# A change to a kernel

A Trainium2 kernel in raw Bass. Each change is traced through the code before it is run; then its result is given, and at the end why.

## The inputs

From the reference program:

~~~python
D_MODEL = 1024
BATCH = 1
SEQ = 512
DEPTH = 2
N_MIXERS = 2
PLE_DIM = 256
CONV_DIM = D_MODEL
CONV_WIDTH = 31
HEAD_DIM = 64
HEADS_PER_GROUP = 8
DILATION_GROUPS = ((128, 1), (512, 4), (2048, 16))
N_GROUPS = len(DILATION_GROUPS)
QKV_DIM = N_GROUPS * HEADS_PER_GROUP * HEAD_DIM
ATTN_OUT_DIM = HEADS_PER_GROUP * HEAD_DIM
BLOCK = 128
ROPE_THETA = 500000.0
ROT_DIM = HEAD_DIM // 4
EPS = 1e-6
NEG_INF = -1e30
N_CONV_LAYERS = (DEPTH + 1) // 2
N_ATTN_LAYERS = DEPTH // 2
OUT_SCALE = (2.0 * DEPTH) ** -0.5
PLE_SCALE = 0.5
DEPTH_2 = 1
CHUNK = 64
ATT_HEADS = 8
ATT_KV_HEADS = 2
ATT_HEAD_DIM = 64
IDX_HEADS = 8
IDX_HEAD_DIM = 64
TOPK_MAX = 256
Q_BLOCK = 128
MLSTM_HEADS = 4
MLSTM_QK_DIM = 64
MLSTM_V_DIM = 128
CONV_WIDTH_2 = 4
MIX_A = ATT_HEADS * ATT_HEAD_DIM
MIX_B = MLSTM_HEADS * MLSTM_V_DIM
D_FF = 2816
D_IN = sum(SPLIT_WIDTHS)
_drawn_inputs = setup_inputs
def setup_inputs(seed=0):
    out = dict(first_inputs(seed))
    for name, value in second_inputs(seed + 1).items():
        if name != "x":
            out[name + "_2"] = value
    return out
def setup_inputs(seed=0):
    import zlib
    import numpy as np
    out = dict(_drawn_inputs(seed))
    spreads = {}
    factors = {'norm_g': 7.191,
     'conv_dw_b': 5.406,
     'conv_ln_g': 8.0,
     'conv_ln_b': 8.0,
     'attn_q_norm': 8.0,
     'attn_k_norm': 8.0,
     'ple_norm_g': 33.731,
     'ffn1_norm_2': 5.276,
     'mix_norm_2': 3.849,
     'q_norm_2': 94.389,
     'k_norm_2': 92.637,
     'idx_k_norm_2': 112.232,
     'conv_b_2': 28.871,
     'b_i_2': 200.0,
     'b_f_2': 39.472,
     'm_head_norm_2': 64.0,
     'ffn2_norm_2': 23.702}
    for name, (base, spread) in spreads.items():
        noise = np.random.default_rng([zlib.crc32(name.encode()), seed]).standard_normal(out[name].shape)
        drawn = base * np.exp(spread * noise) if base else spread * noise
        out[name] = __import__('jax').numpy.asarray(drawn.astype(out[name].dtype))
    for name, factor in factors.items():
        out[name] = (out[name] * factor).astype(out[name].dtype)
    return out
~~~

## The kernel

This version passes the check below. Parts that the changes do not touch are left out, as marked.

~~~python
from collections import defaultdict
from contextlib import ExitStack, contextmanager
import numpy as np
import concourse.bass as bass
from concourse import mybir
P = 128
S = 512
D = 1024
KC = D // P
RING = 4
AHEAD = 2
EPS = 1e-6
NEG = -1e30
TAKEN = -3e38
CONV_W = 31
D_FF = 2816
FF = D_FF // P
HEAD = 64
GROUPS = 3
TOPK = 128
MH = 4
NQ = S // P
# ... lines 23 to 41 left out
TILES = (34, 4, 8, 8, 40, 4, 8, 2 * FF, 24, 24, 12, 12, 8, 2 * FF, 24)
# ... lines 43 to 49 stand in the diff
DIAG = (1, 1, 1, 2, 1, 1, 1, 2)
# ... lines 51 to 57 left out
    def at(self, sem, off=0):
        v = self.n.get(sem, 0) + off
        if self.i is not None and self.rate.get(sem, 0):
            if v <= 0 and not isinstance(sem, str):
                raise ValueError(f"a wait in a loop against {v}: {sem.name}")
            return self.i * self.rate[sem] + v
        return v
    def up(self, sem, by=1):
        self.n[sem] = self.n.get(sem, 0) + by
        return self.at(sem)
    @contextmanager
    def repeat(self, eng, times, rates):
        before = dict(self.n)
# ... lines 71 to 82 left out
SUM_SLOT = {t + 1: n for n, t in enumerate(QK_TILES)}
# ... lines 84 to 93 stand in the diff
    with ctx:
        def sb(name, shape, dt=F32):
            return ctx.enter_context(nc.sbuf_tensor(name, shape, dt))
        def sem(name):
            return ctx.enter_context(nc.semaphore(name))
        X = sb("X", [P, KC, S])
# ... lines 100 to 106 left out
        sq = sb("sq", [P, 2, S])
# ... lines 108 to 110 left out
        rs = sb("rs", [P, S])
        rx = sb("rx", [P, S])
        ps = ctx.enter_context(nc.psum_tensor("ps", [P, 8, S], F32))
        def const(name, n=P):
            return con[:, CONSTS[name]:CONSTS[name] + n]
        def col(name, j=0, n=1):
            return par[:, PARAMS[name] + j:PARAMS[name] + j + n]
        ident = const("ident")
        ones = const("ones")
        head_ones = const("head_ones")
        def scope(*specs):
            with ExitStack() as s:
                return [s.enter_context(nc.sbuf_tensor(n, sh, dt)) for n, sh, dt in specs]
        with ExitStack() as s_first:
            ex, at_C, at_S = [s_first.enter_context(nc.sbuf_tensor(n, [P, S], F32)) for n in ("ex", "at_C", "at_S")]
# ... lines 126 to 144 left out
        with ExitStack() as s_mix:
            def keep(n, sh, dt):
# ... lines 147 to 154 stand in the diff
                    ("ml_EB", [P, S]), ("ml_cT", [P, NQ, 4]))]
                ml_sm, ml_g = scope(("ml_sm", [P, S], F32), ("ml_g", [4, 4, S], F32))
                ml_NM, ml_NMd, ml_E = scope(("ml_NM", [P, S], F32), ("ml_NMd", [P, NQ, P], F32),
# ... lines 158 to 172 stand in the diff
        read_out = sem("read_out")
# ... lines 174 to 176 left out
        gated = sem("gated")
        sq_done = sem("sq_done")
        sq_used = sem("sq_used")
        r0_done = sem("r0_done")
# ... lines 181 to 190 left out
        rs_done = sem("rs_done")
        tmp_done = sem("tmp_done")
        split_hi = sem("split_hi")
        split_lo = sem("split_lo")
        act_out = sem("act_out")
        dve_out = sem("dve_out")
        pe_out = sem("pe_out")
        pool_out = sem("pool_out")
        rot_done = sem("rot_done")
        n_done = sem("n_done")
# ... lines 201 to 207 left out
        v_turned = sem("v_turned")
        v_copied = sem("v_copied")
        small_turned = sem("small_turned")
        small_copied = sem("small_copied")
# ... lines 212 to 220 left out
        qk_copied = sem("qk_copied")
# ... lines 222 to 230 left out
        followed = {}
# ... lines 232 to 235 left out
                if v and s not in (tile_done, read_out, "prep", "tile") and s not in landed:
# ... lines 237 to 245 left out
        def dsa_chunk(m):
# ... lines 247 to 254 stand in the diff
        V0 = GROUPS * 4
        def attention_over(k, chunk=(), unit=()):
            for kind, sems in (("chunk", chunk), ("unit", unit)):
                for s in sems:
                    k.n[s] = k.n.get(s, 0) + TIMES[kind]
        def bank_of(tile):
            return tile % 4
# ... lines 262 to 302 left out
        def _(act):
            k = Counts()
            k.up(x_summed)
            def link(instr):
                instr.then_inc(act_chain, 1)
                act.wait_ge(act_chain, k.up(act_chain))
            def copy(out_ap, in_ap):
                return act.activation(out_ap, in_ap, ACT.Copy)
            def prep():
                n = k.n.get("prep", 0)
                s = n % RING
                act.wait_ge(landed[s], k.up(landed[s], 16))
                if n >= RING:
                    act.wait_ge(tile_done, k.at("prep", 1 - RING))
                copy(w_hi[:, s, :], w_raw[:, s, :]).then_inc(hi_done, 1)
                k.up("prep")
            def prep_rates(tiles, **more):
                return {"prep": tiles, **{landed[s]: 4 * tiles for s in range(RING)}}
            def square(src):
                n = k.n.get(sq_done, 0)
                if n >= 2:
                    act.wait_ge(sq_used, k.at(sq_done, -1))
                act.activation(sq[:, n % 2, :], src, ACT.Square).then_inc(sq_done, 1)
                k.up(sq_done)
            def logs():
                act.preload_act_table_set("natural_log_exp_and_others")
            def guess(bank, scale, made=None, times=1):
                made = x_totalled if made is None else made
                act.wait_ge(made, k.up(made, times))
                if k.n.get(r0_done, 0):
                    act.wait_ge(rs_done, k.at(r0_done))
                link(act.activation(r0[:, :], ps[:, bank, :], ACT.Ln, bias=col("eps"), scale=scale))
                act.activation(r0[:, :], r0[:, :], ACT.Exp, scale=-0.5).then_inc(r0_done, 1)
                k.up(r0_done)
# ... lines 337 to 365 left out
            def ple(hi, gain):
# ... lines 367 to 369 left out
                for u in range(KC):
                    if u:
                        prep()
                    k.up(tile_done)
                    act.wait_ge(read_out, k.up(read_out))
# ... lines 375 to 381 stand in the diff
                    for _ in range(parts):
# ... lines 383 to 388 stand in the diff
                with k.repeat(act, FF // 2, {scaled: 2, tmp_done: 2, gated: 2, split_hi: 2, **prep_rates(4)}) as i:
                    for j in range(2):
                        prep()
                        act.wait_ge(scaled, k.up(scaled))
                        act.activation(sq[:, j, :], sq[:, j, :], ACT.Silu).then_inc(gated, 1)
# ... lines 394 to 555 left out
            begin(k, 7)
# ... lines 557 to 563 stand in the diff
            for t in range(13):
                if t == 2:
                    act.wait_ge(small_turned, 1)
                    act.activation(IW[:, :, :], ps[:, 4, :].rearrange("p (b r) -> p b r", r=P)[:, :, 0:8],
                                   ACT.Copy, scale=(HEAD ** -0.5) * (8 ** -0.5)).then_inc(small_copied, 1)
# ... lines 569 to 572 left out
                    act.activation(ml_m[:, 0, :], ml_m[:, 0, :], ACT.Ln, bias=1.0).then_inc(logs_done, 1)
                if 0 <= t - 2 < MH:
                    act.wait_ge(conv_done, t - 1)
                    act.activation(ml_U[:, t - 2, :], ml_h[:, :], ACT.Silu).then_inc(xc_done, 1)
                if 0 <= t - 4 < MH:
                    h = t - 4
# ... lines 579 to 600 stand in the diff
                if phase == 1 and h < MH:
# ... lines 602 to 606 left out
                    for b in range(NQ):
                        at = key_block(b)
                        last = act.activation(ml_E[:, at.start:at.start + P], ml_NMd[:, b, :], ACT.Exp,
                                              bias=ml_cT[:, b, h:h + 1])
                        if b < NQ - 1:
                            last = act.activation(ml_E[:, at.start + P:at.stop], ml_NM[:, P * (b + 1):S], ACT.Exp,
                                                  bias=ml_cT[:, b, h:h + 1])
                        last.then_inc(decay_done, 1)
                if s_ - 1 in HEAD_SUMS:
                    kind, _ = HEAD_SUMS[s_ - 1]
# ... lines 617 to 656 stand in the diff
                act.wait_ge(m_done, k.up(m_done))
                act.activation(ds_P[:, u % 2, 0:n], ds_P[:, u % 2, 0:n], ACT.Exp, bias=ds_st[:, u, 1:2],
                               accum_out=ds_st[:, u, 2:3]).then_inc(e_done, 1)
                k.up(e_done)
            exps(0)
# ... lines 662 to 681 stand in the diff
                for _ in range(3):
                    prep()
                act.wait_ge(tile_done, k.up(tile_done, 3))
                act.activation(mg_s[:, :, :], ps[:, 4 * (m % 2):4 * (m % 2) + 2, :], ACT.Sigmoid).then_inc(gated, 1)
                k.up(gated)
                act.wait_ge(tmp_done, k.up(tmp_done))
                copy(m_hi[:, 2 * m:2 * m + 2, :], mg_t[:, :, :]).then_inc(split_hi, 1)
# ... lines 689 to 700 left out
        def _(dve):
            k = Counts()
            k.up(x_summed)
            def link(instr):
                instr.then_inc(dve_chain, 1)
                dve.wait_ge(dve_chain, k.up(dve_chain))
            def prep():
                n = k.n.get("prep", 0)
                s = n % RING
                dve.wait_ge(hi_done, k.up(hi_done))
                dve.tensor_tensor(w_lo[:, s, :], w_raw[:, s, :], w_hi[:, s, :].bitcast(F32), ALU.subtract)\
                    .then_inc(lo_done, 1)
                k.up("prep")
            def prep_rates(tiles):
                return {"prep": tiles, hi_done: tiles}
            def newton(bank, scale, to, made=None, times=1):
                k.up(x_totalled if made is None else made, times)
                dve.wait_ge(r0_done, k.up(r0_done))
                link(dve.tensor_scalar(var[:, :], ps[:, bank, :], scale, EPS, ALU.mult, ALU.add))
                refine(to)
# ... lines 721 to 777 left out
                    dve.tensor_tensor(tmp[:, v, :], ps[:, bank_of(k.n["prep"] - AHEAD - 1), :], rx[:, :], ALU.mult)\
# ... lines 779 to 786 left out
            def adds_to_x(parts, scale, hi, lo, gain, squared=True, between=None):
                if squared:
                    link(dve.memset(var[:, :], 0.0))
                for u in range(KC):
                    for _ in range(parts):
                        prep()
                    if u and squared:
                        split_x(u - 1, 1, hi, lo, gain)
                    if between is not None:
                        between(u)
                    dve.wait_ge(tile_done, k.up(tile_done, parts))
                    bank = bank_of(k.n["prep"] - AHEAD - 1) if parts == 1 else u % 4
                    add_x(u, 1, ps[:, bank:bank + 1, :], scale, read_out)
                if squared:
                    split_x(KC - 1, 1, hi, lo, gain)
# ... lines 802 to 808 left out
                        dve.tensor_tensor(sq[:, j, :], ps[:, bank_of(k.n["prep"] - AHEAD - 1), :], rx[:, :],
                                          ALU.mult).then_inc(scaled, 1)
# ... lines 811 to 813 left out
                        dve.tensor_tensor(tmp[:, j, :], ps[:, bank_of(k.n["prep"] - AHEAD - 1), :], rx[:, :],
                                          ALU.mult).then_inc(read_out, 1)
# ... lines 816 to 924 left out
            def gate(a):
                dve.wait_ge(o_done, UNITS * (a + 1))
                dve.wait_ge(gated, silus + a + 1)
                dve.tensor_tensor(tmp[:, 0, :].rearrange("p (l r) -> p r l", r=4),
                                  ps[:, 6, :].rearrange("p (r l) -> p r l", r=4),
                                  at_SG[:, a % 2, :].rearrange("p (l r) -> p r l", r=4), ALU.mult)\
                    .then_inc(tmp_done, 1)
                k.up(tmp_done)
                split(at_Yl[:, a, :], tmp[:, 0, :], at_Yh[:, a, :])
# ... lines 934 to 999 left out
            adds_to_x(3, 0.5, None, None, None)
            stage_end(dve, "dve", k, 8)
# ... lines 1002 to 1007 stand in the diff
                if t == 0:
                    dve.tensor_copy(ml_g[:, 0, :], ml_sm[32:36, :])
# ... lines 1010 to 1012 left out
                    dve.tensor_scalar(ml_g[:, 1, :], ml_g[:, 1, :], par[0:4, PARAMS["b_f"]:PARAMS["b_f"] + 1],
                                      None, ALU.add).then_inc(gates_in, 1)
# ... lines 1015 to 1027 left out
                if t == 4:
# ... lines 1029 to 1032 left out
                    link(dve.tensor_tensor_scan(g[:, 2, :], g[:, 3, :], g[:, 1, :], 0.0, ALU.mult, ALU.add))
                    link(dve.tensor_tensor(g[:, 0, :], g[:, 0, :], g[:, 2, :], ALU.subtract))
# ... lines 1035 to 1040 stand in the diff
                    dve.wait_ge(sums_made, h)
                    link(dve.tensor_scalar(tmp[:, 0, :], ps[:, 3, :], -1.0, None, ALU.mult))
# ... lines 1043 to 1047 left out
                if phase == 1 and h < MH:
# ... lines 1049 to 1052 left out
                    instr.then_inc(diag_done, 1)
                if phase == 2 and h < MH:
                    dve.wait_ge(kq_made, h + 1)
                    for b in range(NQ):
                        dve.wait_ge(decay_done, NQ * h + b + 1)
# ... lines 1058 to 1064 stand in the diff
                    kind, m = HEAD_SUMS[s_ - 1]
                    newton(7, 1.0 / (P if kind == "h" else HEAD), rs, sq_used)
                    if kind == "c":
                        src, gain = dsa_chunk(m)
                        dve.scalar_tensor_tensor(src, src, col(gain), rs[:, :], ALU.mult, ALU.mult)\
                            .then_inc(n_done, 1)
                        dve.wait_ge(n_done, k.up(n_done))
                    else:
                        link(dve.scalar_tensor_tensor(tmp[:, 0, :], ml_h[:, :], col("m_head", m), rs[:, :],
                                                      ALU.mult, ALU.mult))
                        dve.tensor_tensor(tmp[:, 1, :], tmp[:, 0, :], ml_U[:, 8 + m, :], ALU.mult)\
                            .then_inc(tmp_done, 1)
# ... lines 1077 to 1122 stand in the diff
                dve.tensor_scalar(ds_st[:, u, 1:2], ds_st[:, u, 0:1], -1.0, None, ALU.mult).then_inc(m_done, 1)
# ... lines 1124 to 1130 stand in the diff
            for u in range(32):
# ... lines 1132 to 1135 left out
                link(dve.reciprocal(ds_st[:, u, 3:4], ds_st[:, u, 2:3]))
# ... lines 1137 to 1142 stand in the diff
            k.up(t_done, 2)
# ... lines 1144 to 1146 left out
            for m in range(4):
# ... lines 1148 to 1156 left out
                split(m_lo[:, 2 * m:2 * m + 2, :], mg_t[:, :, :], m_hi[:, 2 * m:2 * m + 2, :])
# ... lines 1158 to 1163 stand in the diff
            ffn_up()
# ... lines 1165 to 1169 left out
        def _(pe):
# ... lines 1171 to 1190 left out
            def blocks(hi, lo, n=KC, at=0, first=0):
                return [(first + b, hi[:, at + b, :], lo[:, at + b, :]) for b in range(n)]
# ... lines 1193 to 1201 left out
            def sum_squares(c, n, bank=4, lhsT=None):
                pe.wait_ge(sq_done, k.up(sq_done))
                pe.matmul(ps[:, bank, :], ones if lhsT is None else lhsT, sq[:, (k.n[sq_done] - 1) % 2, :],
                          start=c == 0, stop=c == n - 1).then_inc(sq_used, 1)
                k.up(sq_used)
# ... lines 1207 to 1229 left out
            def up():
                for u in range(2):
                    pe.wait_ge(read_out, k.at(read_out, -1))
                    tile([(bank_of(k.n["tile"]), True, True, blocks(H_hi, H_lo))], None if u else arrivals())
                    if u == 0:
                        norm()
                    tile([(bank_of(k.n["tile"]), True, True, blocks(H_hi, H_lo))])
                    k.up(read_out)
                with k.repeat(pe, FF // 2 - 1, {"tile": 4, lo_done: 4, read_out: 2}):
                    for u in range(2):
                        pair(H_hi, H_lo)
                k.up(split_lo, FF)
# ... lines 1242 to 1398 left out
            down(READ0[8], bank_of(TILES0[8] - 2))
# ... lines 1400 to 1405 stand in the diff
                single(H_hi, H_lo, None if t else arrivals(), READ0[9] - 3 + bank_of(k.n["tile"]) if t < 4 else 0)
                if t == 1:
                    pe.wait_ge(read_out, k.at(read_out, -1))
                    for b in range(NQ):
                        mm = pe.transpose(ps[:, 4, b * P:(b + 1) * P], ml_sm[:, b * P:(b + 1) * P], ident)
                    mm.then_inc(small_turned, 1)
                if t == 3:
                    pe.wait_ge(late_loaded, 16)
                if 0 <= t - 3 < MH:
                    h = t - 3
                    pe.wait_ge(xc_done, h + 1)
                    if h:
                        pe.wait_ge(qk_copied, h)
# ... lines 1419 to 1448 stand in the diff
                        mm = pe.matmul(ps[:, 5 - n, :],
                                       con[0:4, h:h + 1].to_broadcast([4, P]),
                                       ml_m[:, n, :], start=True, stop=True)
                    mm.then_inc(max_made, 1)
# ... lines 1453 to 1459 left out
                if phase == 2 and h < MH:
                    if h:
                        pe.wait_ge(h_done, h)
                    for b in range(NQ):
                        pe.wait_ge(kq_done, NQ * h + b + 1)
                        for bank, w in ((2, ml_U[:, 4 + h, b * P:(b + 1) * P]), (3, ones)):
# ... lines 1466 to 1511 stand in the diff
                if u >= 2:
                    pe.wait_ge(m_done, k.up(m_done))
# ... lines 1514 to 1519 stand in the diff
                if u < 32:
                    b = units[u][2]
                    pe.wait_ge(p_done, k.up(p_done))
                    for kb in range(b + 1):
                        mm = pe.transpose(ps[:, 6 + u % 2, kb * P:(kb + 1) * P],
                                          ds_P[:, u % 2, kb * P:(kb + 1) * P], ident)
                    mm.then_inc(t_done, 1)
# ... lines 1527 to 1540 stand in the diff
                    k.up(o_done)
            k.up(m_done, 2)
            k.up(split_lo, 4)
# ... lines 1544 to 1552 stand in the diff
            stage_end(pe, "pe", k, 11)
# ... lines 1554 to 1565 left out
def _tiles(w):
    k, m = w.shape
    return w.reshape(k // P, P, m // P, P).transpose(2, 1, 0, 3)
# ... lines 1569 to 1586 left out
    spill = nc.dram_tensor("spill", (P, KC, S), F32, kind="Internal").ap()
# ... lines 1588 to 1590 left out
def _arrays(x, p, positions, norm_g, conv_w_in, conv_dw, conv_dw_b, conv_ln_g, conv_ln_b, conv_w_out, attn_w_in,
# ... lines 1592 to 1597 left out
    at = [0]
    def put(tiles):
        n, width = len(tiles), tiles.reshape(len(tiles), P, -1).shape[2]
        weights[at[0]:at[0] + n, :, :width] = tiles.reshape(n, P, width)
        at[0] += n
    def paired(a, b):
        return np.stack([_tiles(a), _tiles(b)], axis=1).reshape(-1, P, a.shape[0])
# ... lines 1605 to 1629 left out
    put(np.stack([t[n] for c in range(4) for n in [s + 4 * g + c for g in range(3) for s in (0, 12, 24)] + [36 + c]]))
# ... lines 1631 to 1634 left out
    q, kk, v, iq, ik, iw, mx, mv, mi, mf, mo, ga, gb = np.split(
# ... lines 1636 to 1646 stand in the diff
            put(g[2 * m:2 * m + 2])
            put(pr[m:m + 1])
# ... lines 1649 to 1689 left out
        axis=1).astype(f)
# ... lines 1691 to 1705 left out
~~~

## The check

Each version is built for the chip and then run in the instruction-level simulator with its race detector on. The run must end, and the outputs must be finite and agree with the reference within bounds. A version can fail by a data race, a semaphore race, a deadlock, NaN or inf, wrong values, a read of memory that it has not written, or a refusal by the build. The simulator fills memory that was never written with NaN and refuses most reads of bytes that still belong to an earlier tile.

## Change 1, to the kernel above

~~~diff
--- before.py
+++ after.py
@@ -43,7 +43,7 @@
 TILES0 = [sum(TILES[:n]) for n in range(15)]
 READ0 = [4 + sum(READS[:n]) for n in range(15)]
 LAST = 14
-BARRIERS = (4, 9, 10)
+BARRIERS = (4,)
 PI = 3.1415925
 ROUND = 1.5 * 2.0 ** 23
 TURN = (6.28125, 0.0019350051879882812, 3.019916e-07)
@@ -84,10 +84,13 @@
 ROT_SLOT = {t + 2: n for n, t in enumerate(QK_TILES)}
 V_SLOT = {3 * g + 3: g for g in range(GROUPS)}
 UNITS = 8
-KVI_TILES = 3
-HEAD_SUMS = {1: ("c", 0), 2: ("c", 1), 3: ("h", 0), 4: ("c", 2), 5: ("c", 3), 6: ("h", 1), 7: ("c", 4),
-             8: ("c", 5), 9: ("h", 2), 12: ("h", 3)}
-DSA_TILES = 11
+IDX_TILE = 5
+HEAD_SUMS = {2: ("c", 0), 3: ("h", 0), 5: ("c", 2), 6: ("h", 1), 7: ("c", 3), 8: ("c", 4), 9: ("h", 2),
+             10: ("c", 5), 12: ("h", 3)}
+MIX_TILES = (("v", 3), ("kv", 0), ("kv", 2), ("o", 0), ("q", 0), ("q", 1), ("o", 1), ("q", 2), ("q", 3), ("o", 2),
+             ("o", 3))
+TOP_ROUNDS = {**{s: 1 for s in (-2, -1, 0, 1)}, **{s: 2 for s in (2, 3, 4, 5)}, **{s: 3 for s in (6, 7, 8, 9)}}
+GATE_AT = {8 * m + u: (m, n) for m in range(4) for n, u in enumerate((1, 3, 6))}
 TIMES = {"chunk": 4 * len(QK_TILES), "unit": 4 * UNITS}
 def build(nc, weights, x_in, ple_in, pos_in, params_in, consts_in, masks_in, out, spill):
     ctx = ExitStack()
@@ -147,8 +150,11 @@
                 return s_mix.enter_context(nc.sbuf_tensor(n, sh, dt))
             yb_hi, yb_lo = keep("yb_hi", [P, 4, S], F32R), keep("yb_lo", [P, 4, S], F32R)
             IW = keep("IW", [P, NQ, 8], F32)
-            ds_U = keep("ds_U", [P, 8, S], F32)
             ds_kvi = keep("ds_kvi", [P, 3, S], F32)
+            ds_acc = keep("ds_acc", [P, 9 * P], F32)
+            ds_P, ds_PT = keep("ds_P", [P, 2, S], F32), keep("ds_PT", [P, 2, S], F32)
+            ds_st, ds_mx = keep("ds_st", [P, 32, 4], F32), keep("ds_mx", [P, 8], F32)
+            ds_U = X
             with ExitStack() as s_ml:
                 ml_U, ml_k, ml_m, ml_h, ml_EB, ml_cT = [s_ml.enter_context(nc.sbuf_tensor(n, sh, F32)) for n, sh in (
                     ("ml_U", [P, 12, S]), ("ml_k", [HEAD, MH, S]), ("ml_m", [4, 2, S]), ("ml_h", [P, S]),
@@ -158,15 +164,13 @@
                                             ("ml_E", [P, 10 * P], F32))
             ya_hi, ya_lo = keep("ya_hi", [P, 4, S], F32R), keep("ya_lo", [P, 4, S], F32R)
             mb = keep("mb", [P, KC, S], F32)
-            (ds_acc, ds_bias, ds_P, ds_PT, ds_st, ds_mx) = scope(
-                ("ds_acc", [P, S], F32), ("ds_bias", [P, NQ - 1, S], F32), ("ds_P", [P, 2, S], F32),
-                ("ds_PT", [P, 2, S], F32), ("ds_st", [P, 32, 4], F32), ("ds_mx", [P, 8], F32))
             mg_s, mg_t = scope(("mg_s", [P, 2, S], F32), ("mg_t", [P, 2, S], F32))
         landed = [sem(f"landed{i}") for i in range(RING)]
         x_loaded = [sem(f"x_loaded{q}") for q in range(4)]
         par_loaded, late_loaded, con_loaded, ple_loaded, mask_loaded, pos_loaded = (sem(n) for n in (
             "par_loaded", "late_loaded", "con_loaded", "ple_loaded", "mask_loaded", "pos_loaded"))
-        stored, spilled, restored = sem("stored"), sem("spilled"), sem("restored")
+        stored, spilled, restored, x_kept, x_back = (sem(n) for n in (
+            "stored", "spilled", "restored", "x_kept", "x_back"))
         hi_done = sem("hi_done")
         lo_done = sem("lo_done")
         tile_done = sem("tile_done")
@@ -247,8 +251,22 @@
             if m < 2:
                 return ds_kvi[:, m, :], ("k_norm2", "idx_norm")[m]
             return ds_U[:, m - 2, :], "q_norm2"
-        def dsa_out(t):
-            return ds_kvi[:, t, :] if t < KVI_TILES else ds_U[:, t - KVI_TILES, :]
+        def mix_out(s_):
+            kind, n = MIX_TILES[s_]
+            if kind in ("v", "o"):
+                return ml_U[:, (4 if kind == "v" else 8) + n, :]
+            return ds_U[:, n, :] if kind == "q" else ds_kvi[:, n, :]
+        def first_out(t):
+            if t == 0:
+                return ml_sm[:, :]
+            if t < IDX_TILE:
+                return ml_U[:, t - 1, :]
+            if t == IDX_TILE:
+                return ds_kvi[:, 1, :]
+            return ds_U[:, t - 2, :] if t < 10 else ml_U[:, t - 6, :]
+        def allowed(b):
+            at = (0, 0, 2 * P, 5 * P)[b]
+            return ds_acc[:, at:at + P * (b + 1)]
         def key_block(b):
             at = (0, 512, 1024, 896)[b]
             return slice(at, at + S - P * b)
@@ -375,7 +393,7 @@
                     act.activation(sq[:, u % 2, :], tmp[:, u % 2, :], ACT.Sigmoid).then_inc(gated, 1)
                     k.up(gated)
                     new_x(u, 1, hi, gain, x_new)
-            def adds_to_x(parts, hi, gain, squared=True, between=None):
+            def adds_to_x(parts, hi, gain, squared=True, between=None, keep=False):
                 for u in range(KC):
                     if between is not None:
                         between(u)
@@ -383,6 +401,8 @@
                         prep()
                     if squared:
                         new_x(u, 1, hi, gain, read_out)
+                    if keep:
+                        act.dma_start(spill[:, u:u + 1, :], X[:, u:u + 1, :]).then_inc(x_kept, 16)
             def ffn_up():
                 logs()
                 guess(4, 1.0 / D)
@@ -557,7 +577,8 @@
             ffn_up()
             stage_end(act, "act", k, 7)
             begin(k, 8)
-            adds_to_x(3, None, None)
+            act.wait_ge(restored, 16)
+            adds_to_x(3, None, None, keep=True)
             stage_end(act, "act", k, 8)
             begin(k, 9)
             norm()
@@ -579,22 +600,39 @@
                     act.wait_ge(qk_made, h + 1)
                     copy(ml_U[0:HEAD, h, :], ps[0:HEAD, 6, :])
                     copy(ml_k[:, h, :], ps[0:HEAD, 7, :]).then_inc(qk_copied, 1)
-                if 0 <= t - 7 < MH:
-                    h = t - 7
-                    act.wait_ge(v_turned, V0 + h + 1)
-                    copy(ml_U[:, 4 + h, :], ps[:, 5, :]).then_inc(v_copied, 1)
+                if t == IDX_TILE + 2:
+                    logs()
+                    guess(4, 1.0 / HEAD, sq_used)
                 if t == 10:
                     act.wait_ge(small_turned, 2)
                     copy(ml_cT[:, :, :], ps[:, 4, 0:16].rearrange("p (b h) -> p b h", h=4)).then_inc(small_copied, 1)
+                if t == 12:
+                    act.wait_ge(v_turned, V0 + 1)
+                    copy(ml_U[:, 4, :], ps[:, 5, :]).then_inc(v_copied, 1)
                 prep()
+                if t == IDX_TILE + 1:
+                    act.wait_ge(x_kept, 16 * KC)
                 act.wait_ge(tile_done, k.up(tile_done))
-                src = ps[:, bank_of(k.n["prep"] - AHEAD - 1), :]
-                out_t = ml_sm[:, :] if t == 0 else ml_U[:, t - 1, :]
-                act.activation(out_t, src, ACT.Copy if t < 9 else ACT.Sigmoid).then_inc(read_out, 1)
+                copy(first_out(t), ps[:, bank_of(k.n["prep"] - AHEAD - 1), :]).then_inc(read_out, 1)
                 k.up(read_out)
+                if t == IDX_TILE:
+                    act.wait_ge(read_out, k.at(read_out))
+                    square(first_out(t))
+                if t >= 10:
+                    n = P * (t - 8)
+                    for h in range(8):
+                        act.wait_ge(pe_out, k.up(pe_out))
+                        if h >= 2 or t > 10:
+                            act.wait_ge(dve_out, k.up(dve_out))
+                        act.activation(ds_P[:, h % 2, 0:n], ps[:, 6 + h % 2, 0:n], ACT.Relu).then_inc(act_out, 1)
+                        k.up(act_out)
+            k.up(dve_out, 2)
             logs()
             for s_ in range(15):
                 h, phase = divmod(s_, 3)
+                if s_ < 3:
+                    act.wait_ge(v_turned, V0 + s_ + 2)
+                    copy(ml_U[:, 5 + s_, :], ps[:, 5 if s_ == 0 else 7, :]).then_inc(v_copied, 1)
                 if phase == 0 and h:
                     act.wait_ge(h_done, h)
                     square(ml_h[:, :])
@@ -617,40 +655,24 @@
                     guess(7, 1.0 / (P if kind == "h" else HEAD), sq_used)
                 if phase == 2 and h:
                     split(yb_hi[:, h - 1, :], 1)
-                if s_ == 11:
+                if s_ == 5:
                     act.wait_ge(v_turned, V0 + MH + 1)
                     copy(ds_kvi[:, 2, :], ps[:, 7, :]).then_inc(v_copied, 1)
-                if s_ < DSA_TILES:
+                if s_ < len(MIX_TILES):
                     prep()
                     act.wait_ge(tile_done, k.up(tile_done))
-                    copy(dsa_out(s_), ps[:, (s_ + 1) % 2, :]).then_inc(read_out, 1)
+                    gate = MIX_TILES[s_][0] == "o"
+                    act.activation(mix_out(s_), ps[:, (s_ + 1) % 2, :], ACT.Sigmoid if gate else ACT.Copy)\
+                        .then_inc(read_out, 1)
                     k.up(read_out)
-                    if s_ + 1 in HEAD_SUMS and HEAD_SUMS[s_ + 1][0] == "c":
-                        act.wait_ge(read_out, k.at(read_out))
-                        square(dsa_out(s_))
+                    if gate:
+                        logs()
+                if HEAD_SUMS.get(s_ + 1, "h")[0] == "c":
+                    act.wait_ge(read_out, k.at(read_out))
+                    square(dsa_chunk(HEAD_SUMS[s_ + 1][1])[0])
             k.up(n_done, 6)
             stage_end(act, "act", k, 9)
             begin(k, 10)
-            def gate():
-                act.wait_ge(tile_done, k.up(tile_done, 3))
-                act.activation(sq[:, 0:2, :], ps[:, 0:2, :], ACT.Sigmoid).then_inc(gated, 1)
-                k.up(gated)
-            for b in range(1, NQ):
-                for h in range(8):
-                    if b == 1 and h in (2, 4, 6):
-                        prep()
-                    act.wait_ge(pe_out, k.up(pe_out))
-                    if h >= 2 or b > 1:
-                        act.wait_ge(dve_out, k.up(dve_out))
-                    act.activation(ds_P[:, h % 2, 0:P * (b + 1)], ps[:, 4 + h % 2, 0:P * (b + 1)], ACT.Relu)\
-                        .then_inc(act_out, 1)
-                    k.up(act_out)
-                if b == 1:
-                    gate()
-                for _ in range(3):
-                    prep()
-                gate()
-            k.up(dve_out, 2)
             units = [(c, half, b) for c in range(4) for half in range(2) for b in range(NQ)]
             def exps(u):
                 n = P * (units[u][2] + 1)
@@ -662,20 +684,29 @@
             for u in range(32):
                 if u < 31:
                     exps(u + 1)
+                if u - 1 in GATE_AT and GATE_AT[u - 1][1] == 1:
+                    act.wait_ge(tile_done, k.at(tile_done))
+                    act.activation(sq[:, 0:2, :], ps[:, 0:2, :], ACT.Sigmoid).then_inc(gated, 1)
+                    k.up(gated)
+                    logs()
                 n = P * (units[u][2] + 1)
                 act.wait_ge(t_done, k.up(t_done))
                 if u >= 2:
                     act.wait_ge(o_done, k.up(o_done))
                 copy(ds_PT[:, u % 2, 0:n], ps[:, 6 + u % 2, 0:n]).then_inc(pt_done, 1)
                 k.up(pt_done)
+                if u in GATE_AT:
+                    prep()
+                    k.up(tile_done)
                 if u % 8 == 0 and u:
                     act.wait_ge(o_done, k.at(o_done, 1))
-                    copy(ya_hi[:, u // 8 - 1, :], ps[:, (u // 8 - 1) % 2, :]).then_inc(split_hi, 1)
+                    copy(ya_hi[:, u // 8 - 1, :], ps[:, 2 + (u // 8 - 1) % 2, :]).then_inc(split_hi, 1)
                     k.up(split_hi)
             k.up(o_done, 2)
             act.wait_ge(o_done, k.at(o_done))
-            copy(ya_hi[:, 3, :], ps[:, 1, :]).then_inc(split_hi, 1)
+            copy(ya_hi[:, 3, :], ps[:, 3, :]).then_inc(split_hi, 1)
             k.up(split_hi)
+            act.dma_start(X[:, :, :], spill).then_inc(x_back, 16)
             stage_end(act, "act", k, 10)
             begin(k, 11)
             for m in range(4):
@@ -1002,6 +1033,27 @@
             begin(k, 9)
             newton(4, 1.0 / D, rx)
             normed("mix")
+            def top_rounds(s_):
+                b = TOP_ROUNDS[s_]
+                acc = allowed(b)
+                for _ in range(4):
+                    link(dve.max(ds_mx[:, :], acc))
+                    link(dve.match_replace(acc, ds_mx[:, :], acc, TAKEN))
+                if TOP_ROUNDS.get(s_ + 1) != b:
+                    link(dve.tensor_scalar(acc, acc, TAKEN, -NEG, ALU.is_equal, ALU.mult))
+                    link(dve.tensor_scalar(acc, acc, NEG, None, ALU.add))
+            def index_scores(b):
+                acc = allowed(b)
+                for h in range(8):
+                    dve.wait_ge(act_out, k.up(act_out))
+                    if h == 0:
+                        instr = dve.tensor_scalar(acc, ds_P[:, 0, 0:P * (b + 1)], IW[:, b, 0:1], None, ALU.mult)
+                    else:
+                        instr = dve.scalar_tensor_tensor(acc, ds_P[:, h % 2, 0:P * (b + 1)], IW[:, b, h:h + 1], acc,
+                                                         ALU.mult, ALU.add)
+                    instr.then_inc(dve_out, 1)
+                    dve.wait_ge(dve_out, k.up(dve_out))
+                link(dve.tensor_tensor(acc[:, b * P:(b + 1) * P], acc[:, b * P:(b + 1) * P], const("diag_block"), ALU.add))
             for t in range(13):
                 prep()
                 dve.wait_ge(read_out, k.up(read_out))
@@ -1035,6 +1087,16 @@
                     link(dve.tensor_tensor_scan(g[:, 3, :], g[:, 0, :], g[:, 0, :], 0.0, ALU.max, ALU.max))
                     link(dve.tensor_scalar(ml_m[:, 0, :], g[:, 3, :], -1.0, None, ALU.mult))
                     dve.tensor_tensor(ml_m[:, 1, :], ml_m[:, 0, :], g[:, 2, :], ALU.subtract).then_inc(gates_done, 1)
+                if t == IDX_TILE + 2:
+                    newton(4, 1.0 / HEAD, rs, sq_used)
+                    dve.scalar_tensor_tensor(ds_kvi[:, 1, :], ds_kvi[:, 1, :], col("idx_norm"), rs[:, :], ALU.mult,
+                                             ALU.mult).then_inc(n_done, 1)
+                    k.up(n_done)
+                if t >= 10:
+                    index_scores(t - 9)
+                if t - 13 in TOP_ROUNDS:
+                    top_rounds(t - 13)
+            k.up(pe_out, 24)
             for s_ in range(15):
                 h, phase = divmod(s_, 3)
                 if phase == 0 and h:
@@ -1058,7 +1120,7 @@
                         at = key_block(b)
                         dve.scalar_tensor_tensor(ml_E[:, at], flat(ps[:, 4:7, :])[:, at], HEAD ** -0.5, ml_E[:, at],
                                                  ALU.mult, ALU.mult).then_inc(kq_done, 1)
-                if s_ < DSA_TILES:
+                if s_ < len(MIX_TILES):
                     prep()
                     k.up(read_out)
                 if s_ - 1 in HEAD_SUMS:
@@ -1077,46 +1139,24 @@
                         dve.wait_ge(tmp_done, k.up(tmp_done))
                 if phase == 2 and h:
                     split(yb_lo[:, h - 1, :], tmp[:, 1, :], yb_hi[:, h - 1, :])
+                if s_ in TOP_ROUNDS:
+                    top_rounds(s_)
             stage_end(dve, "dve", k, 9)
             begin(k, 10)
+            units = [(c, half, b) for c in range(4) for half in range(2) for b in range(NQ)]
             def gate(m):
+                dve.wait_ge(tile_done, TILES0[10] + 3 * (m + 1))
                 dve.wait_ge(gated, k.up(gated))
-                dve.tensor_tensor(mb[:, 2 * m:2 * m + 2, :], sq[:, 0:2, :], ps[:, 2:4, :], ALU.mult)\
+                dve.tensor_tensor(mb[:, 2 * m:2 * m + 2, :], sq[:, 0:2, :], ps[:, 0:2, :], ALU.mult)\
                     .then_inc(read_out, 1)
-            for b in range(1, NQ):
-                n = P * (b + 1)
-                acc = ds_acc[:, 0:n]
-                for h in range(8):
-                    if b == 1 and h in (2, 4, 6):
-                        prep()
-                    dve.wait_ge(act_out, k.up(act_out))
-                    if h == 0:
-                        instr = dve.tensor_scalar(acc, ds_P[:, 0, 0:n], IW[:, b, 0:1], None, ALU.mult)
-                    else:
-                        instr = dve.scalar_tensor_tensor(acc, ds_P[:, h % 2, 0:n], IW[:, b, h:h + 1], acc,
-                                                         ALU.mult, ALU.add)
-                    instr.then_inc(dve_out, 1)
-                    dve.wait_ge(dve_out, k.up(dve_out))
-                link(dve.tensor_tensor(ds_acc[:, b * P:n], ds_acc[:, b * P:n], const("diag_block"), ALU.add))
-                for turn in range(TOPK // 8):
-                    if b == 1 and turn == 1:
-                        gate(0)
-                    if turn in (2, 5, 8):
-                        prep()
-                    link(dve.max(ds_mx[:, :], acc))
-                    link(dve.match_replace(acc, ds_mx[:, :], acc, TAKEN))
-                link(dve.tensor_scalar(acc, acc, TAKEN, -NEG, ALU.is_equal, ALU.mult))
-                link(dve.tensor_scalar(ds_bias[:, b - 1, 0:n], acc, NEG, None, ALU.add))
-                gate(b)
-            k.up(pe_out, 24)
-            units = [(c, half, b) for c in range(4) for half in range(2) for b in range(NQ)]
+                k.up(read_out)
             def masked(u):
                 b = units[u][2]
                 n = P * (b + 1)
                 if u >= 2:
                     dve.wait_ge(t_done, k.up(t_done))
                 dve.wait_ge(s_done, k.up(s_done))
-                bias = const("diag_block") if b == 0 else ds_bias[:, b - 1, 0:n]
+                bias = const("diag_block") if b == 0 else allowed(b)
                 link(dve.tensor_tensor_reduce(out=ds_P[:, u % 2, 0:n], in0=ps[:, 4 + u % 2, 0:n], in1=bias,
                                               scale=HEAD ** -0.5, scalar=TAKEN, op0=ALU.add, op1=ALU.max,
                                               accum_out=ds_st[:, u, 0:1]))
@@ -1124,7 +1164,7 @@
                 k.up(m_done)
             def out_lo(c):
                 dve.wait_ge(split_hi, k.up(split_hi))
-                dve.tensor_tensor(ya_lo[:, c, :], ps[:, c % 2, :], ya_hi[:, c, :].bitcast(F32), ALU.subtract)\
+                dve.tensor_tensor(ya_lo[:, c, :], ps[:, 2 + c % 2, :], ya_hi[:, c, :].bitcast(F32), ALU.subtract)\
                     .then_inc(split_lo, 1)
                 k.up(split_lo)
             masked(0)
@@ -1137,6 +1177,10 @@
                 dve.tensor_scalar(ds_P[:, u % 2, 0:n], ds_P[:, u % 2, 0:n], ds_st[:, u, 3:4], None, ALU.mult)\
                     .then_inc(p_done, 1)
                 k.up(p_done)
+                if u in GATE_AT:
+                    prep()
+                if u - 1 in GATE_AT and GATE_AT[u - 1][1] == 2:
+                    gate(GATE_AT[u - 1][0])
                 if u % 8 == 0 and u:
                     out_lo(u // 8 - 1)
             out_lo(3)
@@ -1158,6 +1202,7 @@
                 dve.wait_ge(split_lo, k.at(split_lo))
             stage_end(dve, "dve", k, 11)
             begin(k, 12)
+            dve.wait_ge(x_back, 16)
             adds_to_x(1, 1.0, H_hi, H_lo, "ffn2")
             stage_end(dve, "dve", k, 12)
             begin(k, 13)
@@ -1400,6 +1445,13 @@
             squared()
             stage_end(pe, "pe", k, 8)
             begin(k, 9)
+            def turn_values(h, bank):
+                pe.wait_ge(read_out, k.at(read_out, -1))
+                if h:
+                    pe.wait_ge(v_copied, V0 + h)
+                for b in range(NQ):
+                    mm = pe.transpose(ps[:, bank, b * P:(b + 1) * P], ml_U[:, 4 + h, b * P:(b + 1) * P], ident)
+                mm.then_inc(v_turned, 1)
             norm()
             k.up(split_lo, KC)
             for t in range(13):
@@ -1419,30 +1471,46 @@
                     pe.matmul(ps[0:HEAD, 6, :], col("w_mq", HEAD * h, HEAD), ml_U[:, h, :], start=True, stop=True)
                     pe.matmul(ps[0:HEAD, 7, :], col("w_mk", HEAD * h, HEAD), ml_U[:, h, :], start=True, stop=True)\
                         .then_inc(qk_made, 1)
-                if 0 <= t - 6 < MH:
-                    h = t - 6
-                    pe.wait_ge(read_out, k.at(read_out, -1))
-                    if h:
-                        pe.wait_ge(v_copied, V0 + h)
-                    for b in range(NQ):
-                        mm = pe.transpose(ps[:, 5, b * P:(b + 1) * P], ml_U[:, 4 + h, b * P:(b + 1) * P], ident)
-                    mm.then_inc(v_turned, 1)
+                if t == IDX_TILE + 1:
+                    pe.wait_ge(small_copied, 1)
+                    sum_squares(0, 1, 4, head_ones)
+                    k.up(rs_done)
+                    k.up(r0_done)
                 if t == 9:
-                    pe.wait_ge(small_copied, 1)
+                    pe.wait_ge(rs_done, k.at(rs_done))
                     pe.wait_ge(gates_done, 1)
                     for b in range(NQ):
                         mm = pe.transpose(ps[:, 4, 4 * b:4 * b + 4], ml_g[:, 0, b * P:(b + 1) * P], ident[0:4, 0:4])
                     mm.then_inc(small_turned, 1)
+                if t >= 11:
+                    turn_values(t - 11, 5)
+                if t >= 10:
+                    b = t - 9
+                    if t == 10:
+                        pe.wait_ge(read_out, k.at(read_out, -1))
+                        pe.wait_ge(n_done, k.up(n_done))
+                        pe.wait_ge(qk_copied, MH)
+                    for h in range(8):
+                        if h >= 2 or b > 1:
+                            pe.wait_ge(act_out, k.up(act_out))
+                        rows = slice(HEAD * (h % 2), HEAD * (h % 2) + HEAD)
+                        pe.matmul(ps[:, 6 + h % 2, 0:P * (b + 1)], ds_U[rows, 4 + h // 2, b * P:(b + 1) * P],
+                                  ds_kvi[rows, 1, 0:P * (b + 1)], start=True, stop=True).then_inc(pe_out, 1)
+                        k.up(pe_out)
+            pe.wait_ge(act_out, k.up(act_out, 2))
+            k.up(dve_out, 24)
             for s_ in range(15):
                 h, phase = divmod(s_, 3)
-                if s_ < DSA_TILES:
+                if s_ < len(MIX_TILES):
                     pe.wait_ge(read_out, k.at(read_out, -1))
                     tile([((s_ + 1) % 2, True, True, blocks(H_hi, H_lo))])
                     k.up(read_out)
+                if s_ < 2:
+                    turn_values(2 + s_, 7)
                 if phase == 0 and h < MH:
                     if h == 0:
                         pe.wait_ge(small_copied, 2)
-                        pe.wait_ge(v_copied, V0 + MH)
+                        pe.wait_ge(v_copied, V0 + 2)
                     else:
                         pe.wait_ge(kq_done, NQ * h)
                     for n in range(2):
@@ -1466,46 +1534,37 @@
                             mm = pe.matmul(ps[:, bank, P * b:S], w, ml_E[:, key_block(b)], start=b == 0,
                                            stop=b == NQ - 1, skip_group_check=True)
                     mm.then_inc(sums_made, 1)
-                if s_ == 10:
+                if s_ == 4:
                     pe.wait_ge(rs_done, k.at(rs_done))
+                    pe.wait_ge(read_out, k.at(read_out, -1))
                     for b in range(NQ):
                         mm = pe.transpose(ps[:, 7, b * P:(b + 1) * P], ds_kvi[:, 2, b * P:(b + 1) * P], ident)
                     mm.then_inc(v_turned, 1)
                 if s_ in HEAD_SUMS:
                     pe.wait_ge(rs_done, k.at(rs_done))
-                    if s_ == 12:
+                    if s_ == 2:
+                        pe.wait_ge(v_copied, V0 + MH)
+                    if s_ == 5:
                         pe.wait_ge(v_copied, V0 + MH + 1)
                     sum_squares(0, 1, 7, None if HEAD_SUMS[s_][0] == "h" else head_ones)
                     k.up(rs_done)
                     k.up(r0_done)
             k.up(split_lo, MH)
-            k.up(n_done, 6)
+            k.up(n_done, 5)
             stage_end(pe, "pe", k, 9)
             begin(k, 10)
-            def branch(n):
+            def branch(m, n):
                 if n == 0:
                     pe.wait_ge(read_out, k.at(read_out))
                 if n < 2:
                     tile([(n, True, True, blocks(H_hi, H_lo))])
                 else:
-                    tile([(2 + m, True, True, blocks(yb_hi, yb_lo, n=4, first=4 * m)) for m in range(2)])
+                    pe.wait_ge(gated, followed[9, gated] + m + 1)
+                    pe.wait_ge(split_lo, k.at(split_lo))
+                    tile([(i, True, True, blocks(yb_hi, yb_lo, n=4, first=4 * i)) for i in range(2)])
                     k.up(read_out)
-            for b in range(1, NQ):
-                for h in range(8):
-                    if b == 1 and h in (2, 4, 6):
-                        branch(h // 2 - 1)
-                    if h >= 2 or b > 1:
-                        pe.wait_ge(act_out, k.up(act_out))
-                    rows = slice(HEAD * (h % 2), HEAD * (h % 2) + HEAD)
-                    pe.matmul(ps[:, 4 + h % 2, 0:P * (b + 1)], ds_U[rows, 4 + h // 2, b * P:(b + 1) * P],
-                              ds_kvi[rows, 1, 0:P * (b + 1)], start=True, stop=True).then_inc(pe_out, 1)
-                    k.up(pe_out)
-                for n in range(3):
-                    branch(n)
-            pe.wait_ge(read_out, k.at(read_out))
-            pe.wait_ge(act_out, k.up(act_out, 2))
-            k.up(dve_out, 24)
             units = [(c, half, b) for c in range(4) for half in range(2) for b in range(NQ)]
+            values = k.n[split_lo]
             def scores(u):
                 c, half, b = units[u]
                 rows = slice(HEAD * half, HEAD * half + HEAD)
@@ -1514,6 +1573,8 @@
                 pe.matmul(ps[:, 4 + u % 2, 0:P * (b + 1)], ds_U[rows, c, b * P:(b + 1) * P],
                           ds_kvi[rows, 0, 0:P * (b + 1)], start=True, stop=True).then_inc(s_done, 1)
                 k.up(s_done)
+            pe.wait_ge(n_done, k.at(n_done))
+            pe.wait_ge(rs_done, k.at(rs_done))
             scores(0)
             scores(1)
             for u in range(33):
@@ -1527,14 +1588,16 @@
                     k.up(t_done)
                 if u < 30:
                     scores(u + 2)
+                if u in GATE_AT:
+                    branch(*GATE_AT[u])
                 if u:
                     c, half, b = units[u - 1]
                     rows = slice(HEAD * half, HEAD * half + HEAD)
                     pe.wait_ge(pt_done, k.up(pt_done))
                     if u % 8 == 1 and c >= 2:
-                        pe.wait_ge(split_lo, k.at(split_lo, c - 1))
+                        pe.wait_ge(split_lo, values + c - 1)
                     for kb in range(b + 1):
-                        mm = pe.matmul(ps[rows, c % 2, b * P:(b + 1) * P],
+                        mm = pe.matmul(ps[rows, 2 + c % 2, b * P:(b + 1) * P],
                                        ds_kvi[:, 2, kb * P + rows.start:kb * P + rows.stop],
                                        ds_PT[:, (u - 1) % 2, kb * P:(kb + 1) * P], start=kb == 0, stop=kb == b)
                     mm.then_inc(o_done, 1)
@@ -1544,9 +1607,11 @@
             stage_end(pe, "pe", k, 10)
             begin(k, 11)
             for m in range(4):
-                pe.wait_ge(read_out, k.at(read_out, -1))
+                pe.wait_ge(read_out, k.at(read_out, -1 if m else 0))
                 for n in range(2):
                     tile([(4 * (m % 2) + n, True, True, blocks(H_hi, H_lo))])
+                if m == 0:
+                    pe.wait_ge(split_lo, k.at(split_lo))
                 tile([(4 * (m % 2) + 2 + n, True, True, blocks(ya_hi, ya_lo, n=4, first=4 * n)) for n in range(2)])
                 k.up(read_out)
             k.up(split_lo, 4)
@@ -1636,11 +1701,13 @@
         w, np.cumsum([512, 128, 128, 512, 64, 8, 512, 512, 4, 4, 512, D]), axis=1)
     small = np.zeros((D, P), f)
     small[:, 0:8], small[:, 32:36], small[:, 64:68] = iw, mi, mf
-    for part in (small, mx, mv, mo, kk, np.concatenate([ik, ik], axis=1), v):
+    heads = [64 * h + d for c in range(4) for h in (c, c + 4) for d in range(64)]
+    parts = {"v": _tiles(mv), "o": _tiles(mo), "q": _tiles(q[:, heads]),
+             "kv": np.concatenate([_tiles(kk), _tiles(kk), _tiles(v)])}
+    for part in (small, mx, np.concatenate([ik, ik], axis=1), iq, mv[:, 0:3 * P]):
         put(_tiles(part))
-    heads = [64 * h + d for c in range(4) for h in (c, c + 4) for d in range(64)]
-    put(_tiles(q[:, heads]))
-    put(_tiles(iq))
+    for kind, n in MIX_TILES:
+        put(parts[kind][n:n + 1])
     for gate, proj in ((gb, w_proj_b_2[0]), (ga, w_proj_a_2[0][heads])):
         g, pr = _tiles(gate), wide(proj)
         for m in range(4):
~~~

### Trace

1. Hunks in order:
- `BARRIERS` loses stages 9 and 10. New tables are `MIX_TILES`, `HEAD_SUMS`, `TOP_ROUNDS` and `GATE_AT`.
- Allocation: `ds_acc`, `ds_P`, `ds_PT`, `ds_st` and `ds_mx` move to `keep`. `ds_U = X`, and `ds_bias` goes.
- New semaphores are `x_kept` and `x_back`. New helpers are `mix_out`, `first_out` and `allowed`.
- ACT: stage 8 spills X; stage 9 adds index work and reorders copies; stage 10 moves its sigmoids into the unit loop and adds a reload of X.
- DVE: `top_rounds` and `index_scores` move to stage 9, `gate` into the unit loop, and a wait on `x_back` appears in stage 12.
- PE: `turn_values` uses banks 5 and 7, index scores use 6 and 7, gate tiles use 0 and 1, and outputs use 2 and 3.
- Host: the weight tiles are reordered.

2. Is space exceeded? While the `ml_` tensors live, 16 KiB of `ds_U` leaves. 4.5 (`ds_acc`) + 4 + 4 + 0.5 KiB and 32 bytes arrive, so the sum falls.

3. Do tiles match weights? `put` gives small (t=0), mx (1-4), ik (5), iq (6-9) and v0-2 (10-12). `first_out` gives `ml_sm`, `ml_U[0..3]`, `ds_kvi[1]`, `ds_U[4..7]` and `ml_U[4..6]`. The eleven `MIX_TILES` follow, for 24 tiles, equal to TILES[9]. Kv index 2 is v in the concatenation. Stage 10 has 12 `GATE_AT` entries, equal to TILES[10].

4. Is X saved before it is overwritten? In stage 8 ACT calls `new_x(..., read_out)` and then `act.dma_start(spill[:, u:u+1, :], ...).then_inc(x_kept, 16)`, eight times. The first overwrite is t=6, behind `act.wait_ge(x_kept, 16 * KC)` = 128. Intermediate counts on a shared semaphore would prove nothing, but only the full total is waited on, which is the full-count rule of the Trainium skill's page "DMA: Bandwidth & Descriptors". The earlier reader of `spill` is covered by `restored`. DVE's reads of X for the splits precede tile t=6, since the tiles consume the splits.

5. Is the reload safe? `act.dma_start(X, spill)` follows ACT's wait for all 32 `o_done`. PE issued scores(31) before the last output, and MATMULs complete in program order by the TensorE page. DVE's in-place normalisations of `ds_U` are waited on by PE through `n_done`. DVE waits `x_back` in stage 12 before adding.

6. The early index norm: ACT squares tile 5 after its own `read_out` wait. PE at t=6 waits `small_copied` 1 and writes bank 4. ACT guesses at t=7, DVE follows on `r0_done`, and PE reuses bank 4 at t=9 after `rs_done`. `n_done` totals 1 + 5 (chunks 0,2,3,4,5) = 6. PE counts 1 + 5 and ACT 6, so the counts agree.

7. Index scores: PE waits 6+8+8 = 22 `act_out`, then two more, giving 24. For item i the threshold is i-1, which frees bank 6+i%2. ACT's `dve_out` waits run the same way for `ds_P`. Bank 6/7 use by qk is closed by `qk_copied` MH. At t=10 PE waits `read_out` through t=9, so `ds_U[7]` is written. ACT at t=10 needs PE's work up to t=10 and, from h=2, DVE's `dve_out` of two items before, and DVE needs only ACT; no cycle arises.

8. V transposes: PE t=11 reads `ml_U[4]` (t=10 read out), t=12 `ml_U[5]`, s=0 `ml_U[6]`, s=1 `ml_U[7]` (s=0 read out). ACT copies bank 5 at t=12 and s=0, and bank 7 at s=1 and s=2. Does weakening the wait to `V0 + 2` expose bank 5? The copy at s=0 is exactly V0+2, so bank 5 is free before the max matmul. Bank 7 is free for s=2 through `V0 + MH`. Bank 7 for kv2 at s=4 waits `rs_done`, and s=5 waits V0+5.

9. Squares order on ACT: s=1 c0, s=3 h0, s=4 c2, s=6 h1 then c3, s=7 c4, s=9 h2 then c5, s=12 h3. PE sums at 2,3,5,6,7,8,9,10,12 in that same order. Each chunk's tile (s=1,4,5,7,8) precedes its square.

10. DVE reads `ml_U[8 + m]` at s=4,7,10,13 with no `read_out` wait. Is it ordered? The sigmoids run at s=3,6,9,10, and DVE's newton waits `r0_done` from an ACT Exp issued afterwards. ScalarE is a strict FIFO by the PSUM page, and `qk_copied` on the second of two copies already covers the first, so the later increment covers the sigmoid.

11. Top-k: `allowed` spans 0-2P, 2P-5P and 5P-9P, disjoint within 9P. Each b gets four steps of four rounds, 16 in all, equal to TOPK/8. b=1 is scored at t=10 and ranked at t=11, 12, s=0, 1. Finalisation occurs at s=1,5,9. Taken gives 1e30 - 1e30 = 0; others give NEG.

12. Stage 10 gates, m=0: PE tiles at u=1 and 3. ACT at u=4 waits both (`k.up(tile_done)` twice) and increments `gated`. PE at u=6 waits `gated` and `split_lo`, then overwrites banks 0/1. DVE at u=7 waits `TILES0[10] + 3`, then reads. PE at u=9 waits `read_out`. ACT at u=4 first waits m_done for unit 5, whose scores PE issues at u=3, ahead of branch(0,1). Last trip: PE tiles 25, 27, 30; ACT 28; DVE 31. Reuse of `sq` is closed through PE's `read_out` wait. `followed[9, gated]` comes from left-out lines; the printed use is consistent with a cumulative count.

13. Removed barriers and aliases: `ya_hi` lies over `ml_U[0:4]`, `ya_lo` over `ml_U[4:8]`, and `mb` over `ml_U[8:12]` and `ml_k`. ACT writes `ya_hi` after `o_done`, later than all PE stage-9 reads. DVE writes `ya_lo` after `sums_made`. The `mb` gate comes after DVE's own ordered reads, and PE's of `ml_k` precede `kq_made`. Bank 2's first output follows the sum-of-squares chain from `h_done`; PE's added `n_done` and `rs_done` waits cover bank 7.

14. Stage 11: PE waits every stage-10 `read_out` before banks 0/1, and `split_lo` before banks 2/3 and `ya`. Banks 4-7 at m=1 follow `pt_done` and `split_lo`. DVE's read of `mb` is ordered after its gates by the chain `read_out` → PE → ACT `gated`.

15. No fault follows from the printed lines. The riskiest access is X reused as `ds_U`, closed by `x_kept` at 128, the `o_done` wait before reload, and `x_back`. Remaining doubt lies in left-out count bookkeeping and aliases. The forecast is a pass.

Verdict before the run: it passes the check (chance of passing: 77 in 100).

### Result

The version passed the check. It also gave the right result on a Trainium2 chip.

## Why change 1 passed

A near version failed with a data race:

~~~text
PsumBankConflict: PSUM bank conflict (core 0): PE WRITE(ps) and the earlier DVE READ(ps) both use PSUM bank 0, partitions 0-31, and nothing orders them: the earlier instruction is DVE instruction #1500 and engine PE is only synchronized with DVE instructions through #1499.
Prior Instruction I-5276 : DVE TensorTensor wait:S[gated]>=54 out=[dt.float32@mb_set+3072:[[4096, 128], [1, 1024]]] in=[dt.float32@sq_set:[[1024, 128], [1, 1024]], dt.float32@ps_set:[[4096, 128], [1, 1024]]] op=AluOpType.mult  update:S[read_out]++1
[cut]
~~~

From that version to this one:

~~~diff
--- before.py
+++ after.py
@@ -1608,5 +1608,5 @@
             begin(k, 11)
             for m in range(4):
-                pe.wait_ge(read_out, k.at(read_out, -1))
+                pe.wait_ge(read_out, k.at(read_out, -1 if m else 0))
                 for n in range(2):
                     tile([(4 * (m % 2) + n, True, True, blocks(H_hi, H_lo))])
~~~

The easiest place to break is the stage 10 to 11 hand-over, once `BARRIERS` no longer holds 10. Stage 10's `gate(m)` now reads `ps[:, 0:2, :]`, and the last one runs at DVE's u=31. Stage 11 opens with PE tiles into banks 0 and 1. `pe.wait_ge(read_out, k.at(read_out, -1 if m else 0))` makes PE wait at m=0 for every `read_out` so far, that last gate included. For m above 0 the bank sets alternate through `4 * (m % 2)`, so one outstanding read is harmless.

The near version waited for one fewer at m=0. Its message names the pair's reader: DVE's write at `mb_set+3072`, and 3072 = 6 x 512, so this is `mb[:, 6:8, :]`, the gate of m=3. It reads 1024 columns from bank 0 on, and PE is synchronized only through #1499, one short of #1500. The PE write in bank 0 is the first stage 11 tile.

In the kernel before the change, the barrier stood after stage 10, the gates read banks 2 and 3, and PE ran `pe.wait_ge(read_out, k.at(read_out))` before the units. The deciding rule comes from the message. The Trainium skill's PSUM page agrees: two engines on one bank and quadrant at the same time raise `PSUM_COLLISION`.

The trace in hindsight. The forecast was right. Step 14 decided the place the near version broke: "PE waits every stage-10 `read_out` before banks 0/1". It gave this one line and did not single out the last gate at u=31, though step 12 had located it there. The trace named X reused as `ds_U` as the riskiest access, while the run shown points at the stage 11 hand-over. No step that bears on the result is false; step 1 lists `HEAD_SUMS` among the new tables, though the change only rewrites it. Step 12 rested on left-out lines for `followed[9, gated]`, and the aliases of step 13 and the count bookkeeping were left as doubts. The simulator pass settles that no race or wrong value arises from them there, and the chip run gave the right result.

To carry over. When a stage barrier is removed and the last reads before it move to other PSUM banks, check the first write of the next stage against the final read of those banks: a wait of "all but one" that suits alternating banks inside a loop is one short on its first trip if the one read left out is of a bank that this trip writes.
